# A change to a kernel

A Trainium2 kernel in raw Bass. Each change is traced through the code before it is run; then its result is given, and at the end why.

## The inputs

From the reference program:

~~~python
D_MODEL = 1024
BATCH = 1
SEQ = 512
DEPTH = 1
GRID_W = 64
CTX_LEN = 256
MIX_WIDTH = D_MODEL
POOL_WIDTH = MIX_WIDTH // 2
N_POOL_GROUPS = 4
POOL_GROUP_DIM = POOL_WIDTH // N_POOL_GROUPS
POOL_WINDOWS = (2, 4, 8, 16)
ATTN_WIDTH = MIX_WIDTH - POOL_WIDTH
N_HEADS = 8
HEAD_DIM = ATTN_WIDTH // N_HEADS
NA_KH = 8
NA_KW = 16
NA_QB = 16
NA_KB = 32
NA_NCB = GRID_W // NA_QB
D_FF = 4 * D_MODEL
N_MOD = 6
EPS = 1e-6
N_MEM = 256
MLA_HEADS = 4
QK_NOPE = 128
QK_ROPE = 64
QK_HEAD = QK_NOPE + QK_ROPE
V_HEAD = 128
Q_LORA = 384
KV_LORA = 256
ROPE_THETA = 10000.0
Q_BLOCK = 128
HG_HEADS = 4
HG_DK = 128
HG_DV = 128
HG_CHUNK = 64
MEM_HEADS = 4
MEM_HEAD_DIM = 128
MLA_WIDTH = MLA_HEADS * V_HEAD
HG_KWIDTH = HG_HEADS * HG_DK
HG_WIDTH = HG_HEADS * HG_DV
MEM_WIDTH = MEM_HEADS * MEM_HEAD_DIM
MIX_WIDTH_2 = MLA_WIDTH + HG_WIDTH + MEM_WIDTH
D_FF_2 = -(-8 * D_MODEL // (3 * 256)) * 256
IN_WIDTH = Q_LORA + KV_LORA + QK_ROPE + 2 * HG_KWIDTH + 2 * HG_WIDTH + MEM_WIDTH
def setup_inputs(seed=0):
    out = dict(first_inputs(seed))
    for name, value in second_inputs(seed + 1).items():
        if name != "x":
            out[name + "_2"] = value
    return out
def setup_inputs(seed=0):
    import zlib
    import numpy as np
    out = dict(_drawn_inputs(seed))
    spreads = {}
    factors = {'rpb': 8.0,
     'q_a_norm_2': 3.98,
     'mla_q_norm_2': 4.108,
     'mla_k_norm_2': 4.073,
     'hg_lb_logits_2': 8.0,
     'hg_out_norm_2': 4.307,
     'mem_q_norm_2': 3.57,
     'mla_out_norm_2': 3.622,
     'mem_out_norm_2': 3.83,
     'norm_ffn_2': 2.766}
    for name, (base, spread) in spreads.items():
        noise = np.random.default_rng([zlib.crc32(name.encode()), seed]).standard_normal(out[name].shape)
        drawn = base * np.exp(spread * noise) if base else spread * noise
        out[name] = __import__('jax').numpy.asarray(drawn.astype(out[name].dtype))
    for name, factor in factors.items():
        out[name] = (out[name] * factor).astype(out[name].dtype)
    return out
~~~

## The kernel

This version passes the check below. Parts that the changes do not touch are left out, as marked.

~~~python
from contextlib import ExitStack
import numpy as np
import concourse.bass as bass
from concourse import mybir
F32 = mybir.dt.float32
F32R = mybir.dt.float32r
U8 = mybir.dt.uint8
I32 = mybir.dt.int32
ALU = mybir.AluOpType
ACT = mybir.ActivationFunctionType
AX = mybir.AxisListType.X
EPS = 1e-6
NEG = -1e30
NRAW = 4
NHL = 3
AHEAD = 2
CB = 8
VEC = {}
def _vec_layout():
    at = 0
    for name, n in (("b_mod", 48), ("g_pre_mix", 8), ("g_post_mix", 8), ("g_pre_mlp", 8), ("g_post_mlp", 8),
                    ("pool_scale", 4), ("norm_mix_2", 8), ("norm_mem_2", 8), ("q_a_norm_2", 3),
                    ("kv_a_norm_2", 2), ("mla_q_n", 1), ("mla_q_r", 1), ("mla_k_n", 1), ("mla_k_r", 1),
                    ("lb0", 4), ("lb1", 4), ("hg_out_norm_2", 4), ("mem_q", 1), ("mem_k", 1),
                    ("mla_out_norm_2", 4), ("mem_out_norm_2", 4), ("norm_ffn_2", 8), ("cc", 16)):
        VEC[name] = (at, n)
        at += n
    return at
NVEC = _vec_layout()
O_ID, O_PERM, O_NA, O_CAUSAL, O_INVF, NCST = 0, 128, 256, 1024, 1152, 1153
def plan_weights():
    plan = []
    def tile(name, m, ks, raw=False):
        plan.extend((name, k, m, raw) for k in ks)
    def wide(name, m0, ks):
        plan.extend((name, k, m0 + j, False) for k in ks for j in range(4))
    for m in range(16):
        tile("w_mod", m, range(8), True)
    nxt = 16
    for m in range(12):
        tile("w_in", m, range(8))
        for _ in range(3 if m < 8 else 2):
            tile("w_mod", nxt, range(8), True)
            nxt += 1
    assert nxt == 48
    wide("w_in", 12, range(8))
    for m in range(8):
        tile("w_out", m, range(8))
    for half in range(2):
        for m in range(16):
            tile("w_mlp_in", 16 * half + m, range(8))
        for m in range(8):
            tile("w_mlp_out", m, range(16 * half, 16 * half + 16))
    for m in range(4):
        tile("w_mem_kv_2", m, range(8))
    wide("w_mem_kv_2", 4, range(8))
    for m in (22, 23, 24, 25):
        tile("w_in_2", m, range(8))
    for m in range(3):
        tile("w_in_2", m, range(8))
    for m in (4, 5, 0, 1, 2, 3):
        tile("w_uq_2", m, range(3))
    plan.extend([None] * 6)
    for m in range(3, 6):
        tile("w_in_2", m, range(8))
    for m in range(4):
        tile("w_ukv_2", m, range(2))
    wide("w_ukv_2", 4, range(2))
    for m in (6, 7, 8, 9, 10, 11, 12, 13, 18, 19, 20, 21):
        tile("w_in_2", m, range(8))
    wide("w_in_2", 14, range(8))
    for m in range(8):
        tile("w_out_2", m, range(12))
    for half in range(2):
        for m in range(11):
            tile("w_gate_2", 11 * half + m, range(8))
            tile("w_up_2", 11 * half + m, range(8))
        for m in range(8):
            tile("w_down_2", m, range(11 * half, 11 * half + 11))
    assert len(plan) % CB == 0
    for c in range(0, len(plan), CB):
        assert len({b[3] for b in plan[c:c + CB] if b}) == 1
    return plan
PLAN = plan_weights()
NCHUNK = len(PLAN) // CB
class Eng:
    def __init__(self, e, sem):
        self.e, self.sem, self.n, self.seen = e, sem, 0, {}
    def wait(self, *toks):
        for t in toks:
            if t is None:
                continue
            if isinstance(t, list):
                self.wait(*t)
                continue
            sem, val = t
            if self.seen.get(sem.name, 0) < val:
                self.e.wait_ge(sem, val)
                self.seen[sem.name] = val
    def sig(self, ins):
        self.n += 1
        ins.then_inc(self.sem, 1)
        return (self.sem, self.n)
class Slot:
    def __init__(self, ap):
        self.ap, self.free, self.held = ap, [], False
    def take(self):
        assert not self.held
        self.held = True
        return self.free
    def give(self, *toks):
        assert self.held
        self.held = False
        self.free = list(toks)
class Ring:
    def __init__(self, slots):
        self.slots, self.i = slots, 0
    def next(self):
        s = self.slots[self.i % len(self.slots)]
        self.i += 1
        return s
def build(nc, xt, xn, ctxt, memt, pos, wall, vec, cst, invc, hmask, rpbg, poolw, out, dbg=None):
    ctx = ExitStack()
    with ctx:
        uid = [0]
        def sb(stack, name, shape, dt=F32):
            uid[0] += 1
            return stack.enter_context(nc.sbuf_tensor(f"{name}_{uid[0]}", shape, dt))
        def sem(name):
            return ctx.enter_context(nc.semaphore(name))
        T = Eng(nc.tensor, sem("s_pe"))
        V = Eng(nc.vector, sem("s_dve"))
        A = Eng(nc.scalar, sem("s_act"))
        G = Eng(nc.gpsimd, sem("s_pool"))
        S = Eng(nc.sync, sem("s_sp"))
        def op(E, waits, ins):
            E.wait(*waits)
            return E.sig(ins(E.e))
        dsem = [0]
        def dma(E, waits, pairs):
            E.wait(*waits)
            dsem[0] += 1
            s = sem(f"s_dma{dsem[0]}")
            for dst, src in pairs:
                E.e.dma_start(dst, src).then_inc(s, 16)
            return (s, 16 * len(pairs))
        def view(ap, off, dims):
            return bass.AP(ap.tensor, ap.offset + off, [list(ap.ap[0])] + dims)
# ... lines 149 to 152 left out
        hH = sb(ctx, "hH", [128, 8, 512], F32R)
        hL = sb(ctx, "hL", [128, 8, 512], F32R)
        vecs = sb(ctx, "vecs", [128, NVEC])
        cs = sb(ctx, "cst", [128, NCST])
        ones = sb(ctx, "ones", [128, 128])
        eps = sb(ctx, "eps", [128, 1])
        mod = sb(ctx, "mod", [128, 48, 2])
        coef = sb(ctx, "coef", [128, 5, 8])
# ... lines 161 to 164 left out
        banks = [Slot(ctx.enter_context(nc.psum_tensor(f"bank{i}", [128, 512], F32))[:, :]) for i in range(8)]
        LIN = Ring(banks[0:4])
        SC = Ring(banks[4:7])
        PT = Ring(banks[2:4])
        OUTB = Ring(banks[0:2])
        STAT = banks[7]
        def vc(name, j=0):
            at = VEC[name][0] + j
            return vecs[:, at:at + 1]
        def vcs(name):
            at, n = VEC[name]
            return vecs[:, at:at + n]
        ident = cs[:, O_ID:O_ID + 128]
        perm = cs[:, O_PERM:O_PERM + 128]
        class Stream:
            def __init__(self):
                self.sems = [sem(f"s_raw{i}") for i in range(NRAW)]
                self.raw_free = [[] for _ in range(NRAW)]
                self.hl_free = [[] for _ in range(NHL)]
                self.loaded, self.ready, self.slot = {}, {}, {}
                self.issued = self.prepared = self.nsplit = self.at = 0
                self.last = [[] for _ in range(NCHUNK)]
            def is_raw(self, c):
                return PLAN[c * CB][3]
            def load(self, c):
                assert c == self.issued
                s = c % NRAW
                S.wait(*self.raw_free[s])
                nc.sync.dma_start(raw[s][:, :], wall[c]).then_inc(self.sems[s], 16)
                self.loaded[c] = (self.sems[s], 16 * (c // NRAW + 1))
                self.issued += 1
            def freed(self, c, toks):
                self.raw_free[c % NRAW] = toks
                self.freed_set.add(c)
                while self.issued < NCHUNK and (self.issued - NRAW) in self.freed_set:
                    self.load(self.issued)
            def begin(self):
                self.freed_set = set()
                for c in range(NRAW):
                    self.load(c)
            def prepare(self, c):
# ... lines 206 to 221 left out
                self.freed(c, [rounded, rest])
            def block(self, name, k, m, width=1):
                while PLAN[self.at] is None:
                    self.at += 1
                assert PLAN[self.at][:3] == (name, k, m), (PLAN[self.at], name, k, m)
                c, p = divmod(self.at, CB)
                self.at += width
                while self.prepared <= min(c + AHEAD, NCHUNK - 1) and self.can_prepare(c):
                    self.prepare(self.prepared)
                ends = self.at % CB == 0 or PLAN[self.at] is None
                lo, hi = p * 128, (p + width) * 128
                if self.is_raw(c):
                    return raw[c % NRAW][:, lo:hi], None, self.ready[c], c if ends else None
                h = self.slot[c]
                return wH[h][:, lo:hi], wL[h][:, lo:hi], self.ready[c], c if ends else None
            def can_prepare(self, c):
                p = self.prepared
                if p not in self.loaded:
                    assert p > c
                    return False
                if self.is_raw(p) or p == c:
                    return True
                return sum(not self.is_raw(x) for x in range(c, p + 1)) <= NHL
            def used(self, c, tok):
                if self.is_raw(c):
                    self.freed(c, [tok])
                else:
                    self.hl_free[self.slot[c]] = [tok]
        W = Stream()
        def products(o, w_h, w_l, x_h, x_l, first, last):
            nc.tensor.matmul(o, w_h, x_h, start=first, stop=False)
            nc.tensor.matmul(o, w_h, x_l, start=False, stop=False)
            return nc.tensor.matmul(o, w_l, x_h, start=False, stop=last)
        def linear(name, m, ks, xs, outs):
            tok = None
            for n, k in enumerate(ks):
                w_h, w_l, ready, ends = W.block(name, k, m)
                T.wait(ready)
                for x, o in zip(xs, outs):
                    x_h, x_l, xt_ = x(k)
                    T.wait(xt_)
                    mm = products(o, w_h, w_l, x_h, x_l, n == 0, n == len(ks) - 1)
                if ends is not None or n == len(ks) - 1:
                    tok = T.sig(mm)
                if ends is not None:
                    W.used(ends, tok)
            return tok
        def linear_rows(name, m0, ks, tiles, outs):
            for n, k in enumerate(ks):
                w_h, w_l, ready, ends = W.block(name, k, m0, 4)
                T.wait(ready)
                for x, o in zip(tiles, outs):
                    x_h, x_l, xt_ = x(k)
                    T.wait(xt_)
                    nc.tensor.matmul(o, x_h, w_h, start=n == 0, stop=False)
                    nc.tensor.matmul(o, x_h, w_l, start=False, stop=False)
                    mm = nc.tensor.matmul(o, x_l, w_h, start=False, stop=n == len(ks) - 1)
                if ends is not None or n == len(ks) - 1:
                    tok = T.sig(mm)
                if ends is not None:
                    W.used(ends, tok)
            return tok
        def rest_of(E, src, high, low, toks):
            return op(E, toks, lambda e: e.tensor_tensor(low, src, high.bitcast(F32), ALU.subtract))
        def split(src, high, low, toks, war=(), E1=None, E2=None):
            a = op(E1 or A, [*toks, *war],
                   lambda e: e.activation(high, src, ACT.Copy) if (E1 or A) is A else e.tensor_copy(high, src))
            b = rest_of(E2 or G, src, high, low, [*toks, a, *war])
            return [a, b]
        class Squares:
            def __init__(self, n, E=None):
                self.slot = acc.next()
                self.war = self.slot.take()
                self.n, self.tok, self.E = n, None, E or G
                self.ap = self.slot.ap[:, 0:n]
            def add(self, src, toks):
                if self.tok is None:
                    self.tok = op(A, [*toks, *self.war], lambda e: e.activation(self.ap, src, ACT.Square))
                    return self.tok
                t = tmp.next()
                war = t.take()
                q = t.ap[:, 0:self.n]
                a = op(A, [*toks, *war], lambda e: e.activation(q, src, ACT.Square))
                self.tok = op(self.E, [a, self.tok],
                              lambda e: e.tensor_tensor(self.ap, self.ap, q, ALU.add))
                t.give(self.tok)
                return a
        def inv_rms(parts, n, features):
            war = STAT.take()
            T.wait(*war)
            for i, (sq, rows, toks) in enumerate(parts):
                T.wait(*toks)
                mm = nc.tensor.matmul(STAT.ap[:, 0:n], ones[rows[0]:rows[1], :], sq,
                                      start=i == 0, stop=i == len(parts) - 1)
            summed = T.sig(mm)
            r = rsr.next()
            war = r.take()
            rs = r.ap[:, 0:n]
            ln = op(A, [summed, *war], lambda e: e.activation(rs, STAT.ap[:, 0:n], ACT.Ln,
                                                              bias=eps[:, 0:1], scale=1.0 / features))
            STAT.give(ln)
            ex = op(A, [ln], lambda e: e.activation(rs, rs, ACT.Exp, scale=-0.5))
            return r, rs, ex, summed
        def norm_tiles(srcs, rs, rs_tok, gain, dst, toks, war=(), shift=None):
            done = []
            for j, src in enumerate(srcs):
                t = tmp.next()
                tw = t.take()
                n = src.shape[-1]
                f = t.ap[:, 0:n]
                if shift is None:
                    a = op(V, [rs_tok, *toks[j], *tw], lambda e: e.scalar_tensor_tensor(
                        out=f, in0=src, scalar=gain(j), in1=rs, op0=ALU.mult, op1=ALU.mult))
                else:
                    a = op(V, [rs_tok, *toks[j], *tw], lambda e: e.tensor_tensor(f, src, rs, ALU.mult))
                    a = op(A, [a], lambda e: e.activation(f, f, ACT.Identity, bias=shift(j), scale=gain(j)))
                high, low = dst(j)
                if j % 2:
                    d = split(f, high, low, [a], war, V, G)
                else:
                    d = split(f, high, low, [a], war, A, V)
                t.give(*d)
                done.append(d)
            return done
        def attention(items, scale):
            P = Ring([Slot(sb(ast, "P", [128, 512])[:, :]) for _ in range(3)])
            PTs = Ring([Slot(sb(ast, "PTs", [128, 512])[:, :]) for _ in range(2)])
            st = [dict() for _ in items]
            def scores(i):
                it, b = items[i], SC.next()
                st[i]["bank"] = b
                T.wait(*b.take(), *it["toks"])
                for lhsT, rhs, c0, c1, first, last in it["s"]:
                    mm = nc.tensor.matmul(b.ap[:, c0:c1], lhsT, rhs, start=first, stop=last)
                st[i]["s"] = T.sig(mm)
            def softmax(i):
                it, b = items[i], st[i]["bank"]
                w = it["w"]
                ready = [st[i]["s"]]
                for c0, c1, term, tt in it["add"]:
                    o = b.ap[:, c0:c1]
                    if len(term.shape) == 3:
                        o = o.rearrange("p (a b) -> p a b", b=term.shape[-1])
                    ready = [op(V, [*ready, *tt], lambda e: e.tensor_tensor(o, o, term, ALU.add))]
                sm = small.next()
                war = sm.take()
                mx = op(V, [*ready, *war], lambda e: e.tensor_reduce(sm.ap[:, 0:1], b.ap[:, 0:w], AX, ALU.max,
                                                                     negate=True))
                if scale != 1.0:
                    mx = op(V, [mx], lambda e: e.tensor_scalar(sm.ap[:, 0:1], sm.ap[:, 0:1], scale, None,
                                                               ALU.mult))
                p = P.next()
                pw = p.take()
                ex = op(A, [mx, *pw], lambda e: e.activation(p.ap[:, 0:w], b.ap[:, 0:w], ACT.Exp,
                                                             bias=sm.ap[:, 0:1], scale=scale,
                                                             accum_out=sm.ap[:, 1:2]))
                b.give(ex, mx)
                rc = op(V, [ex], lambda e: e.reciprocal(sm.ap[:, 2:3], sm.ap[:, 1:2]))
                nm = op(G, [ex, rc], lambda e: e.tensor_scalar(p.ap[:, 0:w], p.ap[:, 0:w], sm.ap[:, 2:3],
                                                               None, ALU.mult))
                sm.give(nm, rc)
                st[i]["p"], st[i]["nm"] = p, nm
            def turn(i):
                it, p = items[i], st[i]["p"]
                w = it["w"]
                b = PT.next()
                T.wait(*b.take(), st[i]["nm"])
                for c in range(0, w, 128):
                    mm = nc.tensor.transpose(b.ap[:, c:c + 128], p.ap[:, c:c + 128], ident)
                tr = T.sig(mm)
                p.give(tr)
                q = PTs.next()
                qw = q.take()
                E = A if i % 2 else V
                cp = op(E, [tr, *qw], lambda e: e.activation(q.ap[:, 0:w], b.ap[:, 0:w], ACT.Copy)
                        if E is A else e.tensor_copy(q.ap[:, 0:w], b.ap[:, 0:w]))
                b.give(cp)
                st[i]["q"], st[i]["cp"] = q, cp
            def values(i):
                it, q = items[i], st[i]["q"]
                o, war = it["out"]()
                T.wait(st[i]["cp"], *war, *it["vtoks"])
                for n, v in enumerate(it["v"]):
                    mm = nc.tensor.matmul(o, v, q.ap[:, 128 * n:128 * n + 128], start=n == 0,
                                          stop=n == len(it["v"]) - 1)
                pv = T.sig(mm)
                q.give(pv)
                if it["after"]:
                    it["after"](pv)
            n = len(items)
            for i in range(n + 3):
                if i < n:
                    scores(i)
                    softmax(i)
                if 0 <= i - 2 < n:
                    turn(i - 2)
                if 0 <= i - 3 < n:
                    values(i - 3)
        t_vec = dma(S, [], [(vecs[:, :], vec)])
        st1 = ExitStack()
        hcH = sb(st1, "hcH", [128, 8, 256], F32R)
        hcL = sb(st1, "hcL", [128, 8, 256], F32R)
        xin = ExitStack()
        xq = sb(xin, "xq", [128, 8, 512])
        t_x = [dma(S, [], [(xq[:, 4 * i:4 * i + 4, :], xt[:, 4 * i:4 * i + 4, :])]) for i in range(2)]
        W.begin()
        t_cst = dma(A, [], [(cs[:, :], cst)])
        xc = sb(xin, "xc", [128, 8, 256])
        t_c = dma(A, [], [(xc[:, :, :], ctxt)])
        t_xn = dma(A, [], [(xT[:, :, :], xn)])
        t_one = op(V, [], lambda e: e.memset(ones[:, :], 1.0))
        t_eps = op(V, [], lambda e: e.memset(eps[:, :], EPS))
        T.wait(t_one)
        A.wait(t_eps)
        t_cc = op(A, [t_vec], lambda e: e.activation(vcs("cc"), vcs("cc"), ACT.Silu))
        nc.scalar.preload_act_table_set("natural_log_exp_and_others")
        V.wait(t_vec)
        G.wait(t_vec)
        cc = vcs("cc")
        def mod_tile(m, o):
            for k in range(8):
                w, _, ready, ends = W.block("w_mod", k, m)
                T.wait(ready, t_cc)
                mm = nc.tensor.matmul(o, w, cc[:, 2 * k:2 * k + 2], start=k == 0, stop=k == 7)
            tok = T.sig(mm)
            W.used(ends, tok)
            return tok
        def mod_out(m0, m1, b, tok):
            bm = vcs("b_mod")[:, m0:m1]
            return op(V, [tok], lambda e: e.tensor_tensor(
                mod[:, m0:m1, :], b.ap[:, 0:2 * (m1 - m0)].rearrange("p (m a) -> p m a", a=2),
                view(bm, 0, [[1, m1 - m0], [0, 2]]), ALU.add))
        sq = Squares(512, V)
        for j in range(8):
            sq.add(xq[:, j, :], [t_x[j // 4]])
        sqc = Squares(256, V)
        for j in range(8):
            sqc.add(xc[:, j, :], [t_c])
        r1, rs1, t_rs1, u1 = inv_rms([(sq.ap, (0, 128), [sq.tok])], 512, 1024)
        sq.slot.give(u1)
        r2, rs2, t_rs2, u2 = inv_rms([(sqc.ap, (0, 128), [sqc.tok])], 256, 1024)
        sqc.slot.give(u2)
        b = LIN.next()
        T.wait(*b.take())
        for m in range(16):
            tok = mod_tile(m, b.ap[:, 2 * m:2 * m + 2])
        t_mod = mod_out(0, 16, b, tok)
        b.give(t_mod)
        gp = vcs("g_pre_mix")
        t_co = op(V, [t_mod], lambda e: e.scalar_tensor_tensor(
            out=coef[:, 0, :], in0=mod[:, 8:16, 0], scalar=1.0, in1=gp, op0=ALU.add, op1=ALU.mult))
        t_co = op(V, [t_mod], lambda e: e.scalar_tensor_tensor(
            out=coef[:, 1, :], in0=mod[:, 8:16, 1], scalar=1.0, in1=gp, op0=ALU.add, op1=ALU.mult))
        A.wait(t_co)
        t_h = norm_tiles([xq[:, j, :] for j in range(8)], rs1, t_rs1, lambda j: coef[:, 0, j:j + 1],
                         lambda j: (hH[:, j, :], hL[:, j, :]), [[t_x[j // 4]] for j in range(8)],
                         shift=lambda j: mod[:, j, 0:1])
        r1.give(*t_h[-1], *t_h[-2])
        t_hc = norm_tiles([xc[:, j, :] for j in range(8)], rs2, t_rs2, lambda j: coef[:, 1, j:j + 1],
                          lambda j: (hcH[:, j, :], hcL[:, j, :]), [[t_c]] * 8,
                          shift=lambda j: mod[:, j, 1:2])
        r2.give(*t_hc[-1], *t_hc[-2])
        X = lambda k: (hH[:, k, :], hL[:, k, :], t_h[k])
        XC = lambda k: (hcH[:, k, :], hcL[:, k, :], t_hc[k])
        xin.close()
        stage = [(E.sem, E.n) for E in (V, A, G)]
        for E in (V, A, G):
# ... lines 489 to 494 left out
        vC = sb(st1, "vC", [128, 2, 512])
        pst = ExitStack()
        up = sb(pst, "up", [128, 4, 528])
        pa = Ring([Slot(sb(pst, "pa", [128, 528])[:, :]) for _ in range(2)])
        icn = sb(pst, "icn", [128, 4, 512])
        pw = sb(pst, "pw", [128, 4, 128])
        t_pw = dma(A, [], [(pw[:, :, :], poolw), (icn[:, :, :], invc.partition_broadcast(128))])
        t_pad = [op(G, [], lambda e: e.memset(up[:, :, 0:8], 0.0)),
                 op(G, [], lambda e: e.memset(up[:, :, 520:528], 0.0))]
        mb = banks[7]
        mb_m0 = 16
        nxt = 16
        t_mods = []
        T.wait(*mb.take())
        t_u, t_q, t_k = [], [], []
        for m in range(12):
            b = LIN.next()
            T.wait(*b.take())
            if m < 8:
                tok = linear("w_in", m, range(8), [X], [b.ap])
            else:
                b2 = LIN.next()
                T.wait(*b2.take())
                tok = linear("w_in", m, range(8), [X, XC], [b.ap, b2.ap[:, 0:256]])
# ... lines 519 to 523 left out
            elif m < 8:
                e_ = op(A, [tok], lambda e: e.activation(qT[:, m - 4, :], b.ap, ACT.Copy, scale=0.125))
                t_q.append(e_)
            else:
                e_ = op(A, [tok], lambda e: e.activation(kT[:, m - 8, :], b.ap, ACT.Copy))
                e2 = op(A, [tok], lambda e: e.activation(kcT[:, m - 8, :], b2.ap[:, 0:256], ACT.Copy))
                b2.give(e2)
                t_k.append([e_, e2])
            b.give(e_)
            for _ in range(3 if m < 8 else 2):
                tok = mod_tile(nxt, mb.ap[:, 2 * (nxt - mb_m0):2 * (nxt - mb_m0) + 2])
                nxt += 1
        t_mod2 = mod_out(16, 48, mb, tok)
        mb.give(t_mod2)
        vb = [banks[i] for i in (0, 1, 2, 3, 4, 5)]
        for b in vb:
            T.wait(*b.take())
        tl = [lambda k, i=i: (hH[:, k, 128 * i:128 * i + 128], hL[:, k, 128 * i:128 * i + 128], t_h[k])
              for i in range(4)]
        tl += [lambda k, i=i: (hcH[:, k, 128 * i:128 * i + 128], hcL[:, k, 128 * i:128 * i + 128], t_hc[k])
               for i in range(2)]
        t_proj = linear_rows("w_in", 12, range(8), tl, [b.ap for b in vb])
        t_v = []
        for i, b in enumerate(vb):
            dst = vE[:, i, :] if i < 4 else vC[:, i - 4, :]
            E = A if i % 2 else V
            e_ = op(E, [t_proj], lambda e: e.activation(dst, b.ap, ACT.Copy) if E is A
                    else e.tensor_copy(dst, b.ap))
            b.give(e_)
            t_v.append(e_)
        t_vo = dma(G, t_v[0:4], [(vO[64 * h:64 * h + 64, i, :], vE[64 - 64 * h:128 - 64 * h, i + h, :])
                                 for i in range(3) for h in range(2)])
        t_mix = [None] * 8
        for g, w in enumerate((2, 4, 8, 16)):
            cur, cw, L, step = up[:, g, :], [t_u[g], *t_pad], 528, 1
# ... lines 559 to 575 left out
            t2 = op(G, [t1], lambda e: e.tensor_tensor(t.ap, t.ap, up[:, g, 8:520], ALU.subtract))
            b = LIN.next()
            T.wait(*b.take(), t2, t_pw)
            tok = T.sig(nc.tensor.matmul(b.ap, pw[:, g, :], t.ap, start=True, stop=True))
            t.give(tok)
            t = tmp.next()
            e_ = op(A, [tok, *t.take()], lambda e: e.activation(t.ap, b.ap, ACT.Copy, scale=vc("pool_scale", g)))
            b.give(e_)
            d = split(t.ap, hH[:, g, :], hL[:, g, :], [e_], [t_proj])
            t.give(*d)
            t_mix[g] = d
        pst.close()
        stage = [(E.sem, E.n) for E in (T, V, A, G)]
        for E in (V, A, G):
            E.wait(*stage)
        ast = ExitStack()
        bra = Ring([Slot(sb(ast, "bra", [128, 720])) for _ in range(2)])
        bms = Ring([Slot(sb(ast, "bms", [128, 3, 256])) for _ in range(2)])
        bsem = sem("s_bias")
        bias_n = [0]
        BM = {}
        def bias(h):
            s = bra.next()
            G.wait(*s.take())
            for i in range(16):
                nc.gpsimd.dma_start(s.ap[8 * i:8 * i + 8, 0:713],
                                    bass.AP(rpbg.tensor, rpbg.offset + 945 * h + 15 * i, [[1, 8], [1, 713]])
                                    ).then_inc(bsem, 16)
            bias_n[0] += 256
            t_ld = (bsem, bias_n[0])
            m = bms.next()
            war = m.take()
            toks = []
            for n, j0 in enumerate((16, 8, 0)):
                src = s.ap[:, :].rearrange("p (j f) -> p j f", f=15)[:, 16 - j0:48 - j0, 0:8][:, ::-1, ::-1]
                toks.append(op(V, [t_ld, t_cst, *war], lambda e: e.tensor_tensor(
                    m.ap[:, n, :].rearrange("p (j f) -> p j f", f=8), src,
                    cs[:, O_NA + 256 * n:O_NA + 256 * n + 256].rearrange("p (j f) -> p j f", f=8), ALU.add)))
            s.give(*toks)
            BM[h] = (m, toks)
        items = []
        KS = (0, 64, 192, 256)
        state = {}
        for h in range(8):
            r0 = 64 * (h % 2)
            for nb in range(4):
                ks = KS[nb]
                s_ = [(qT[r0:r0 + 64, h // 2, 128 * nb:128 * nb + 128], kT[r0:r0 + 64, h // 2, ks:ks + 256],
                       0, 256, True, True),
                      (qT[r0:r0 + 64, h // 2, 128 * nb:128 * nb + 128], kcT[r0:r0 + 64, h // 2, :],
                       256, 512, True, True)]
                src = [(vE, ks // 128 + i) if ks % 128 == 0 else (vO, (ks - 64) // 128 + i) for i in range(2)]
                v_ = [a[:, i, 64 * h:64 * h + 64] for a, i in src]
                v_ += [vC[:, i, 64 * h:64 * h + 64] for i in range(2)]
                def out_(h=h, nb=nb, r0=r0):
                    war = []
                    if h % 2 == 0 and nb == 0:
                        state["o"] = OUTB.next()
                        war = state["o"].take()
                    return state["o"].ap[r0:r0 + 64, 128 * nb:128 * nb + 128], war
                def after_(pv, h=h, nb=nb):
                    if h % 2 == 0 or nb < 3:
                        return
                    b = state["o"]
                    t = tmp.next()
                    e_ = op(A, [pv, *t.take()], lambda e: e.activation(
                        t.ap.rearrange("p (r c) -> p c r", c=64), b.ap.rearrange("p (c r) -> p c r", r=8),
                        ACT.Copy))
                    b.give(e_)
                    d = split(t.ap, hH[:, 4 + h // 2, :], hL[:, 4 + h // 2, :], [e_], [t_proj])
                    t.give(*d)
                    t_mix[4 + h // 2] = d
                items.append(dict(s=s_, toks=[t_q[h // 2], *t_k[h // 2], t_cst], w=512, v=v_,
                                  vtoks=[*t_v, t_vo], out=out_, after=after_,
                                  add=None, h=h, n=(0, 1, 1, 2)[nb]))
        class Adds:
            def __init__(self, it, last):
                self.it, self.last = it, last
            def __iter__(self):
                h, n = self.it["h"], self.it["n"]
                if h not in BM:
                    bias(h)
                m, toks = BM[h]
                yield 0, 256, m.ap[:, n, :], toks
                if self.last:
                    m.give((V.sem, V.n))
        for i, it in enumerate(items):
            it["add"] = Adds(it, i % 4 == 3)
        attention(items, 1.0)
        ast.close()
        st1.close()
        def linear_out(name, ks, xs, dst, war):
            sq = Squares(512)
            toks = []
            for m in range(8):
                b = LIN.next()
                T.wait(*b.take())
                tok = linear(name, m, ks, [xs], [b.ap])
                e_ = op(A, [tok, *war], lambda e: e.activation(dst[:, m, :], b.ap, ACT.Copy))
                e2 = sq.add(b.ap, [tok])
                b.give(e_, e2)
                toks.append([e_])
            return toks, sq
        def add_norm(y, toks, sq, c, t_res):
            r, rs, t_rs, u = inv_rms([(sq.ap, (0, 128), [sq.tok])], 512, 1024)
            sq.slot.give(u)
            done = []
            for j in range(8):
                a = op(V, [t_rs, *toks[j]], lambda e: e.scalar_tensor_tensor(
                    out=y[:, j, :], in0=y[:, j, :], scalar=coef[:, c, j:j + 1], in1=rs, op0=ALU.mult,
                    op1=ALU.mult))
                done.append([op(V if j % 2 else G, [a, *t_res[j]],
                                lambda e: e.tensor_tensor(xT[:, j, :], xT[:, j, :], y[:, j, :], ALU.add))])
            r.give(a)
            return done
        st2 = ExitStack()
        y = sb(st2, "y", [128, 8, 512])
        stage = [(E.sem, E.n) for E in (T, V, A, G)] + [t_vo]
        for E in (T, V, A, G):
            E.wait(*stage)
        t_cg = op(V, [t_mod2], lambda e: e.tensor_tensor(coef[:, 2, :], mod[:, 16:24, 0], vcs("g_post_mix"), ALU.mult))
        t_cg = op(V, [t_mod2], lambda e: e.scalar_tensor_tensor(
            out=coef[:, 3, :], in0=mod[:, 32:40, 0], scalar=1.0, in1=vcs("g_pre_mlp"), op0=ALU.add, op1=ALU.mult))
        t_cg = op(V, [t_mod2], lambda e: e.tensor_tensor(coef[:, 4, :], mod[:, 40:48, 0], vcs("g_post_mlp"), ALU.mult))
        V.wait(t_cg)
        A.wait(t_cg)
        MX = lambda k: (hH[:, k, :], hL[:, k, :], t_mix[k])
        t_y, sq = linear_out("w_out", range(8), MX, y, [])
        t_wo = (T.sem, T.n)
        t_r = add_norm(y, t_y, sq, 2, [[t_xn]] * 8)
        def residual_norm(t_r, gain, shift, war, n=512):
            sq = Squares(512, V)
            for j in range(8):
                sq.add(xT[:, j, :], t_r[j])
            r, rs, t_rs, u = inv_rms([(sq.ap, (0, 128), [sq.tok])], 512, 1024)
            sq.slot.give(u)
            t = norm_tiles([xT[:, j, :] for j in range(8)], rs, t_rs, gain,
                           lambda j: (hH[:, j, :], hL[:, j, :]), t_r, war, shift)
            r.give(*t[-1], *t[-2])
            return t
        t_h = residual_norm(t_r, lambda j: coef[:, 3, j:j + 1], lambda j: mod[:, 24 + j, 0:1], [t_wo])
        bH = sb(st2, "bH", [128, 16, 512], F32R)
        bL = sb(st2, "bL", [128, 16, 512], F32R)
        t_b = [[] for _ in range(16)]
        t_free = []
        X = lambda k: (hH[:, k, :], hL[:, k, :], t_h[k])
        for half in range(2):
            for m in range(16):
                b = LIN.next()
                T.wait(*b.take())
                tok = linear("w_mlp_in", 16 * half + m, range(8), [X], [b.ap])
# ... lines 727 to 733 left out
            XB = lambda k: (bH[:, k - 16 * half, :], bL[:, k - 16 * half, :], t_b[k - 16 * half])
# ... lines 735 to 762 left out
        for E in (T, V, A, G, S):
# ... lines 764 to 769 left out
        X = lambda k: (hH[:, k, :], hL[:, k, :], t_h[k])
        XT = [lambda k, i=i: (hH[:, k, 128 * i:128 * i + 128], hL[:, k, 128 * i:128 * i + 128], t_h[k])
              for i in range(4)]
        def project(name, m, ks, xs, n=512):
            b = LIN.next()
            T.wait(*b.take())
            return b, linear(name, m, ks, [xs], [b.ap[:, 0:n]])
        def head_norm(dst, b, tok, gain, n, war=()):
            e_ = op(A, [tok, *war], lambda e: e.activation(dst, b.ap[:, 0:n], ACT.Copy))
            t = tmp.next()
            s_ = op(A, [tok, *t.take()], lambda e: e.activation(t.ap[:, 0:n], b.ap[:, 0:n], ACT.Square))
            b.give(e_, s_)
            r, rs, t_rs, u = inv_rms([(t.ap[:, 0:n], (0, 128), [s_])], n, 128)
            t.give(u)
            d = op(V, [t_rs, e_], lambda e: e.scalar_tensor_tensor(out=dst, in0=dst, scalar=gain, in1=rs,
                                                                   op0=ALU.mult, op1=ALU.mult))
            r.give(d)
            return d
        def group_out(o4, toks, gain, m0):
            sq = Squares(512, V)
            for j in range(4):
                sq.add(o4[:, j, :], toks[j])
            r, rs, t_rs, u = inv_rms([(sq.ap, (0, 128), [sq.tok])], 512, 512)
            sq.slot.give(u)
            t = norm_tiles([o4[:, j, :] for j in range(4)], rs, t_rs, lambda j: vc(gain, j),
                           lambda j: (mix[m0][0][:, j, :], mix[m0][1][:, j, :]), toks)
            r.give(*t[-1], *t[-2])
            t_m[m0:m0 + 4] = t
# ... lines 798 to 800 left out
        ast = sm_
# ... lines 802 to 806 left out
        sq = Squares(256, V)
# ... lines 808 to 814 left out
        XM = lambda k: (hmH[:, k, :], hmL[:, k, :], t_hm[k])
        XMT = [lambda k, i=i: (hmH[:, k, 128 * i:128 * i + 128], hmL[:, k, 128 * i:128 * i + 128], t_hm[k])
# ... lines 817 to 824 left out
        tok = linear_rows("w_mem_kv_2", 4, range(8), XMT, [b.ap for b in vb])
# ... lines 826 to 832 left out
        for E in (V, A, G):
# ... lines 834 to 842 left out
            def out_(m=m):
                def f(nb):
                    war = []
                    if nb == 0:
                        st["o"] = OUTB.next()
                        war = st["o"].take()
                    return st["o"].ap[:, 128 * nb:128 * nb + 128], war
                return f
            def after_(nb):
                def f(pv):
                    if nb < 3:
                        return
                    b = st["o"]
                    e_ = op(A, [pv], lambda e: e.activation(o4[:, m, :], b.ap, ACT.Copy))
                    b.give(e_)
                    tl[m] = [e_]
                return f
            return out_(), after_
        t_oM = [None] * 4
        items = []
# ... lines 863 to 874 left out
        for E in (T, V, A, G, S):
# ... lines 876 to 879 left out
        ast = sl
# ... lines 881 to 885 left out
        war = [tp[0].take(), tp[1].take()]
# ... lines 887 to 889 left out
        TWO_PI = 6.283185307179586
# ... lines 891 to 893 left out
        MAGIC = 12582912.0
        LIM = 3.1415925
# ... lines 896 to 910 left out
        nc.scalar.preload_act_table_set("natural_log_exp_and_others")
        def rope(dst, tok):
            b = LIN.next()
            T.wait(*b.take(), tok, t_cst)
            sw = T.sig(nc.tensor.matmul(b.ap, perm, dst, start=True, stop=True))
            t = tmp.next()
            x1 = op(V, [sw, t_sin, *t.take()], lambda e: e.tensor_tensor(t.ap, b.ap, sinT[:, :], ALU.mult))
            b.give(x1)
            x2 = op(V, [sw, t_cos], lambda e: e.tensor_tensor(dst, dst, cosT[:, :], ALU.mult))
            x3 = op(V, [x1, x2], lambda e: e.tensor_tensor(dst, dst, t.ap, ALU.add))
            t.give(x3)
            return x3
# ... lines 923 to 942 left out
        CQ = lambda k: (cH[:, k, :], cL[:, k, :], t_c[k])
# ... lines 944 to 970 left out
        for E in (V, A, G):
# ... lines 972 to 979 left out
        CK = lambda k: (cH[:, k, :], cL[:, k, :], t_c[k])
        b, tok = project("w_in_2", 5, range(8), X)
# ... lines 982 to 1003 left out
        tok = linear_rows("w_ukv_2", 4, range(2),
                          [lambda k, i=i: (cH[:, k, 128 * i:128 * i + 128], cL[:, k, 128 * i:128 * i + 128], t_c[k])
                           for i in range(4)], [b.ap for b in vb])
# ... lines 1007 to 1013 left out
        for E in (V, A, G):
# ... lines 1015 to 1017 left out
        items = []
# ... lines 1019 to 1034 left out
        for E in (T, V, A, G, S):
# ... lines 1036 to 1087 left out
        tok = t_proj = linear_rows("w_in_2", 14, range(8), XT, [b.ap for b in vb])
# ... lines 1089 to 1094 left out
        PX = Ring([Slot(sb(sg, "PX", [128, 2, 512])) for _ in range(1)])
        AA = Ring([Slot(sb(sg, "AA", [128, 512])) for _ in range(2)])
        EE = Ring([Slot(sb(sg, "EE", [128, 512])) for _ in range(3)])
        KX = Ring([Slot(sb(sg, "KX", [128, 512])) for _ in range(1)])
        SS = Ring([Slot(sb(sg, "SS", [128, 3, 128])) for _ in range(1)])
# ... lines 1100 to 1108 left out
            def level(l, lhs, rhs, toks):
                b = LIN.next()
                T.wait(*b.take(), *toks)
                for c in range(4):
                    mm = nc.tensor.matmul(b.ap[:, 128 * c:128 * c + 128], lhs[:, 128 * c:128 * c + 128],
                                          rhs[:, 128 * c:128 * c + 128], start=True, stop=True)
                tok = T.sig(mm)
                t = op(V, [tok, t_a, t_hm8], lambda e: e.copy_predicated(four(aa.ap[:, :]), msk(l), four(b.ap)))
                b.give(t)
                return tok, t
# ... lines 1119 to 1193 left out
        for E in (T, V, A, G, S):
# ... lines 1195 to 1197 left out
        MM = lambda k: (mix[k // 4 * 4][0][:, k % 4, :], mix[k // 4 * 4][1][:, k % 4, :], t_m[k])
# ... lines 1199 to 1206 left out
        for E in (V, A, G):
# ... lines 1208 to 1211 left out
        X = lambda k: (hH[:, k, :], hL[:, k, :], t_h[k])
# ... lines 1213 to 1215 left out
        for half in range(2):
# ... lines 1217 to 1227 left out
            XB = lambda k: (bH[:, k - 11 * half, :], bL[:, k - 11 * half, :], t_b[k - 11 * half])
# ... lines 1229 to 1267 left out
def _feature_major(a):
    return np.ascontiguousarray(a.T.reshape(-1, 128, a.shape[0]).transpose(1, 0, 2))
def _columns(v):
    return np.ascontiguousarray(v).reshape(-1, 128).T
# ... lines 1272 to 1283 left out
    mats.update(w_in_2=w2, w_uq_2=uq, w_ukv_2=ukv)
# ... lines 1285 to 1303 left out
    rpbg = np.ascontiguousarray(rp[:, ::-1, ::-1]).reshape(8, 945)
# ... lines 1305 to 1311 left out
def kernel(**inputs):
    import concourse.bacc as bacc
    from concourse.bass_utils import run_bass_kernel_spmd as run
    nc = bacc.Bacc("TRN2", target_bir_lowering=False, num_devices=1)
    arrays = _arrays({k: np.asarray(v) for k, v in inputs.items()})
    aps = {k: nc.dram_tensor(f"in_{k}", a.shape, mybir.dt.from_np(a.dtype), kind="ExternalInput").ap()
           for k, a in arrays.items()}
    out = nc.dram_tensor("out_x", (128, 8, 512), F32, kind="ExternalOutput").ap()
    build(nc, *aps.values(), out)
    r = run(nc, [{f"in_{k}": a for k, a in arrays.items()}], core_ids=[0])
    y = r.results[0]["out_x"]
    return np.ascontiguousarray(y.transpose(1, 0, 2).reshape(1024, 512).T)[None]
~~~

## The check

Each version is built for the chip and then run in the instruction-level simulator with its race detector on. The run must end, and the outputs must be finite and agree with the reference within bounds. A version can fail by a data race, a semaphore race, a deadlock, NaN or inf, wrong values, a read of memory that it has not written, or a refusal by the build. The simulator fills memory that was never written with NaN and refuses most reads of bytes that still belong to an earlier tile. The race detector takes semaphore waits and drains, with what follows from them, as order. Queue order serves between TensorE's matmuls and transposes, except in the row-tile case below; on another engine it does not order a compute instruction's write after an earlier compute instruction's read, whatever the distance. It also counts as data races, when nothing orders them, two engines on one PSUM bank and 32-partition quadrant, reads included; two matmuls from different row tiles of one tiling mode into one bank and quadrant; and two Pool instructions in which different Q7 cores both read or both write the same 16 partitions, the cores being counted from each operand's start partition. A wait on an engine's compute instruction covers its earlier compute instructions. Most reads of SBUF or PSUM bytes last written under another tensor's name are refused, padding included.

## Change 1, to the kernel above

~~~diff
--- before.py
+++ after.py
@@ -36,16 +36,20 @@
         plan.extend((name, k, m0 + j, False) for k in ks for j in range(4))
     for m in range(16):
         tile("w_mod", m, range(8), True)
-    nxt = 16
+    late = iter([(sec, k) for sec in range(2, 6) for k in range(8)])
+    def mod_rows():
+        sec, k = next(late)
+        plan.extend(("w_mod", k, 8 * sec + j, True) for j in range(8))
     for m in range(12):
         tile("w_in", m, range(8))
-        for _ in range(3 if m < 8 else 2):
-            tile("w_mod", nxt, range(8), True)
-            nxt += 1
-    assert nxt == 48
+        mod_rows()
     wide("w_in", 12, range(8))
+    for _ in range(16):
+        mod_rows()
     for m in range(8):
         tile("w_out", m, range(8))
+        if m < 4:
+            mod_rows()
     for half in range(2):
         for m in range(16):
             tile("w_mlp_in", 16 * half + m, range(8))
@@ -248,6 +252,31 @@
                 else:
                     self.hl_free[self.slot[c]] = [tok]
         W = Stream()
+        macc = sb(ctx, "macc", [128, 1024])
+        late = dict(n=0, tok=None, war=None, out=[None] * 6)
+        cc = vcs("cc")
+        def mod_rows():
+            sec, k = 2 + late["n"] // 8, late["n"] % 8
+            late["n"] += 1
+            w, _, ready, ends = W.block("w_mod", k, 8 * sec, 8)
+            ck = cc[:, 2 * k:2 * k + 1]
+            if k == 0:
+                t = op(V, [ready, t_cc, late["war"]], lambda e: e.tensor_scalar(macc[:, :], w, ck, None, ALU.mult))
+            else:
+                t = op(V, [ready, late["tok"]], lambda e: e.scalar_tensor_tensor(
+                    out=macc[:, :], in0=w, scalar=ck, in1=macc[:, :], op0=ALU.mult, op1=ALU.add))
+            late["tok"] = t
+            W.used(ends, t)
+            if k == 7:
+                T.wait(*STAT.take(), t)
+                for j in range(8):
+                    mm = nc.tensor.matmul(STAT.ap[:, j:j + 1], macc[:, 128 * j:128 * j + 128], ones[:, 0:1],
+                                          start=True, stop=True)
+                late["war"] = T.sig(mm)
+                d = op(V, [late["war"]], lambda e: e.tensor_tensor(
+                    mod[:, 8 * sec:8 * sec + 8, 0], STAT.ap[:, 0:8], vcs("b_mod")[:, 8 * sec:8 * sec + 8], ALU.add))
+                STAT.give(d)
+                late["out"][sec] = d
         def products(o, w_h, w_l, x_h, x_l, first, last):
             nc.tensor.matmul(o, w_h, x_h, start=first, stop=False)
             nc.tensor.matmul(o, w_h, x_l, start=False, stop=False)
@@ -343,7 +372,7 @@
                 t.give(*d)
                 done.append(d)
             return done
-        def attention(items, scale):
+        def attention(items, scale, tick=None):
             P = Ring([Slot(sb(ast, "P", [128, 512])[:, :]) for _ in range(3)])
             PTs = Ring([Slot(sb(ast, "PTs", [128, 512])[:, :]) for _ in range(2)])
             st = [dict() for _ in items]
@@ -377,7 +406,7 @@
                                                              accum_out=sm.ap[:, 1:2]))
                 b.give(ex, mx)
                 rc = op(V, [ex], lambda e: e.reciprocal(sm.ap[:, 2:3], sm.ap[:, 1:2]))
-                nm = op(G, [ex, rc], lambda e: e.tensor_scalar(p.ap[:, 0:w], p.ap[:, 0:w], sm.ap[:, 2:3],
+                nm = op(V, [ex, rc], lambda e: e.tensor_scalar(p.ap[:, 0:w], p.ap[:, 0:w], sm.ap[:, 2:3],
                                                                None, ALU.mult))
                 sm.give(nm, rc)
                 st[i]["p"], st[i]["nm"] = p, nm
@@ -392,7 +421,7 @@
                 p.give(tr)
                 q = PTs.next()
                 qw = q.take()
-                E = A if i % 2 else V
+                E = A if i % 4 else V
                 cp = op(E, [tr, *qw], lambda e: e.activation(q.ap[:, 0:w], b.ap[:, 0:w], ACT.Copy)
                         if E is A else e.tensor_copy(q.ap[:, 0:w], b.ap[:, 0:w]))
                 b.give(cp)
@@ -417,6 +446,8 @@
                     turn(i - 2)
                 if 0 <= i - 3 < n:
                     values(i - 3)
+                if tick:
+                    tick(i)
         t_vec = dma(S, [], [(vecs[:, :], vec)])
         st1 = ExitStack()
         hcH = sb(st1, "hcH", [128, 8, 256], F32R)
@@ -437,7 +468,6 @@
         nc.scalar.preload_act_table_set("natural_log_exp_and_others")
         V.wait(t_vec)
         G.wait(t_vec)
-        cc = vcs("cc")
         def mod_tile(m, o):
             for k in range(8):
                 w, _, ready, ends = W.block("w_mod", k, m)
@@ -457,14 +487,14 @@
         sqc = Squares(256, V)
         for j in range(8):
             sqc.add(xc[:, j, :], [t_c])
+        b = LIN.next()
+        T.wait(*b.take())
+        for m in range(16):
+            tok = mod_tile(m, b.ap[:, 2 * m:2 * m + 2])
         r1, rs1, t_rs1, u1 = inv_rms([(sq.ap, (0, 128), [sq.tok])], 512, 1024)
         sq.slot.give(u1)
         r2, rs2, t_rs2, u2 = inv_rms([(sqc.ap, (0, 128), [sqc.tok])], 256, 1024)
         sqc.slot.give(u2)
-        b = LIN.next()
-        T.wait(*b.take())
-        for m in range(16):
-            tok = mod_tile(m, b.ap[:, 2 * m:2 * m + 2])
         t_mod = mod_out(0, 16, b, tok)
         b.give(t_mod)
         gp = vcs("g_pre_mix")
@@ -501,11 +531,6 @@
         t_pw = dma(A, [], [(pw[:, :, :], poolw), (icn[:, :, :], invc.partition_broadcast(128))])
         t_pad = [op(G, [], lambda e: e.memset(up[:, :, 0:8], 0.0)),
                  op(G, [], lambda e: e.memset(up[:, :, 520:528], 0.0))]
-        mb = banks[7]
-        mb_m0 = 16
-        nxt = 16
-        t_mods = []
-        T.wait(*mb.take())
         t_u, t_q, t_k = [], [], []
         for m in range(12):
             b = LIN.next()
@@ -530,11 +555,7 @@
                 b2.give(e2)
                 t_k.append([e_, e2])
             b.give(e_)
-            for _ in range(3 if m < 8 else 2):
-                tok = mod_tile(nxt, mb.ap[:, 2 * (nxt - mb_m0):2 * (nxt - mb_m0) + 2])
-                nxt += 1
-        t_mod2 = mod_out(16, 48, mb, tok)
-        mb.give(t_mod2)
+            mod_rows()
         vb = [banks[i] for i in (0, 1, 2, 3, 4, 5)]
         for b in vb:
             T.wait(*b.take())
@@ -589,29 +610,36 @@
         for E in (V, A, G):
             E.wait(*stage)
         ast = ExitStack()
-        bra = Ring([Slot(sb(ast, "bra", [128, 720])) for _ in range(2)])
+        bra = Ring([Slot(sb(ast, "bra", [128, 2, 720])) for _ in range(2)])
         bms = Ring([Slot(sb(ast, "bms", [128, 3, 256])) for _ in range(2)])
-        bsem = sem("s_bias")
+        bsem = [sem("s_bias0"), sem("s_bias1")]
         bias_n = [0]
         BM = {}
+        loaded = {}
+        def bias_load(g):
+            r = bra.next()
+            A.wait(*r.take())
+            for i in range(16):
+                nc.scalar.dma_start(r.ap[8 * i:8 * i + 8, :, 0:713],
+                                  bass.AP(rpbg.tensor, rpbg.offset + 1890 * g + 15 * i, [[1, 8], [945, 2], [1, 713]])
+                                  ).then_inc(bsem[g % 2], 16)
+            loaded[g] = (r, (bsem[g % 2], 256 * (g // 2 + 1)))
         def bias(h):
-            s = bra.next()
-            G.wait(*s.take())
-            for i in range(16):
-                nc.gpsimd.dma_start(s.ap[8 * i:8 * i + 8, 0:713],
-                                    bass.AP(rpbg.tensor, rpbg.offset + 945 * h + 15 * i, [[1, 8], [1, 713]])
-                                    ).then_inc(bsem, 16)
-            bias_n[0] += 256
-            t_ld = (bsem, bias_n[0])
+            if h == 0:
+                bias_load(0)
+            s, t_ld = loaded[h // 2]
+            if h % 2 == 0 and h < 6:
+                bias_load(h // 2 + 1)
             m = bms.next()
             war = m.take()
             toks = []
             for n, j0 in enumerate((16, 8, 0)):
-                src = s.ap[:, :].rearrange("p (j f) -> p j f", f=15)[:, 16 - j0:48 - j0, 0:8][:, ::-1, ::-1]
+                src = s.ap[:, h % 2, :].rearrange("p (j f) -> p j f", f=15)[:, 16 - j0:48 - j0, 0:8][:, ::-1, ::-1]
                 toks.append(op(V, [t_ld, t_cst, *war], lambda e: e.tensor_tensor(
                     m.ap[:, n, :].rearrange("p (j f) -> p j f", f=8), src,
                     cs[:, O_NA + 256 * n:O_NA + 256 * n + 256].rearrange("p (j f) -> p j f", f=8), ALU.add)))
-            s.give(*toks)
+            if h % 2:
+                s.give(*toks)
             BM[h] = (m, toks)
         items = []
         KS = (0, 64, 192, 256)
@@ -661,10 +689,10 @@
                     m.give((V.sem, V.n))
         for i, it in enumerate(items):
             it["add"] = Adds(it, i % 4 == 3)
-        attention(items, 1.0)
+        attention(items, 1.0, lambda i: mod_rows() if i % 2 == 0 and i < 32 else None)
         ast.close()
         st1.close()
-        def linear_out(name, ks, xs, dst, war):
+        def linear_out(name, ks, xs, dst, war, tick=None):
             sq = Squares(512)
             toks = []
             for m in range(8):
@@ -675,6 +703,8 @@
                 e2 = sq.add(b.ap, [tok])
                 b.give(e_, e2)
                 toks.append([e_])
+                if tick:
+                    tick(m)
             return toks, sq
         def add_norm(y, toks, sq, c, t_res):
             r, rs, t_rs, u = inv_rms([(sq.ap, (0, 128), [sq.tok])], 512, 1024)
@@ -693,15 +723,16 @@
         stage = [(E.sem, E.n) for E in (T, V, A, G)] + [t_vo]
         for E in (T, V, A, G):
             E.wait(*stage)
-        t_cg = op(V, [t_mod2], lambda e: e.tensor_tensor(coef[:, 2, :], mod[:, 16:24, 0], vcs("g_post_mix"), ALU.mult))
-        t_cg = op(V, [t_mod2], lambda e: e.scalar_tensor_tensor(
+        MX = lambda k: (hH[:, k, :], hL[:, k, :], t_mix[k])
+        t_y, sq = linear_out("w_out", range(8), MX, y, [], lambda m: mod_rows() if m < 4 else None)
+        t_wo = (T.sem, T.n)
+        t_cg = op(V, late["out"][2:], lambda e: e.tensor_tensor(coef[:, 2, :], mod[:, 16:24, 0], vcs("g_post_mix"),
+                                                               ALU.mult))
+        t_cg = op(V, [], lambda e: e.scalar_tensor_tensor(
             out=coef[:, 3, :], in0=mod[:, 32:40, 0], scalar=1.0, in1=vcs("g_pre_mlp"), op0=ALU.add, op1=ALU.mult))
-        t_cg = op(V, [t_mod2], lambda e: e.tensor_tensor(coef[:, 4, :], mod[:, 40:48, 0], vcs("g_post_mlp"), ALU.mult))
+        t_cg = op(V, [], lambda e: e.tensor_tensor(coef[:, 4, :], mod[:, 40:48, 0], vcs("g_post_mlp"), ALU.mult))
         V.wait(t_cg)
         A.wait(t_cg)
-        MX = lambda k: (hH[:, k, :], hL[:, k, :], t_mix[k])
-        t_y, sq = linear_out("w_out", range(8), MX, y, [])
-        t_wo = (T.sem, T.n)
         t_r = add_norm(y, t_y, sq, 2, [[t_xn]] * 8)
         def residual_norm(t_r, gain, shift, war, n=512):
             sq = Squares(512, V)
~~~

### Trace

1. The hunks in order.
 - `plan_weights`: late `w_mod` chunks become eight m blocks of one k (12 after `w_in` tiles, 16 after the wide `w_in`, 4 inside `w_out`).
 - New `macc` [128,1024] F32, dict `late`, early `cc`, and `mod_rows`, which uses V, T and STAT (bank 7).
 - `attention`: gains `tick`; `nm` moves from G to V; the PTs copy uses A for three items in four.
 - Start: the local `cc` goes, and 16 `mod_tile` calls come before the two `inv_rms`.
 - `w_in` loop: the bank 7 block and `t_mod2` go; `mod_rows()` is called per m.
 - Bias: `bra` becomes [128,2,720], with two semaphores and loads from the scalar queue per pair of heads.
 - Ticks are passed to the first attention and to `linear_out`; the `t_cg` ops move after `linear_out`.

2. Does the plan match the calls? `late` in the plan yields 4*8 = 32 rows, and 12+16+4 = 32 rows are taken. Calls: 12 in the `w_in` loop; `i % 2 == 0 and i < 32` gives i = 0, 2, ..., 30, which is 16; `m < 4` gives 4. Rows 0-7 are sec 2, row 11 is sec 3 k 3, row 12 (first attention tick) is sec 3 k 4, row 27 is sec 5 k 3, and row 31 is sec 5 k 7. Both sides go sec-major, k-minor, so the assertion in `block` holds. Nothing calls `W.block` between the wide `w_in` and the attention.

3. Chunk alignment: 16 initial raw chunks, then an 8-block `w_in` tile and an 8-block row alternate; the wide part is 32 blocks. Each row starts at p = 0, so `lo, hi` are 0 and 1024, and `ends` is c. The replaced late blocks also numbered 32*8 = 256, so later alignment is unchanged.

4. Can the stream run out of loaded chunks over 16 raw ones in a row? At `block` of chunk c, chunk c-1 has gone through `W.used(ends, t)`, so every chunk below c is freed and c+3 is issued. `prepared` reaches c+2 at most. At the last attention rows the ahead chunks are a `w_out` tile and a row; at most `NHL` split chunks lie in [c,p], and a reused split slot belongs to a chunk before c, whose T token is in `hl_free`. The body of `prepare` is partly left out; its interface is not changed.

5. Is raw memory reloaded while V still reads it? `W.used(ends, t)` gives the V token, and `load` does `S.wait(*self.raw_free[s])` before the DMA. V waits `ready` before reading. The next increment of that raw semaphore therefore follows V's wait, so the threshold is not met by a foreign increment.

6. `macc` trips. k = 0 writes by `tensor_scalar` after `ready, t_cc, late["war"]`. k = 1 to 7 wait on `late["tok"]`, V's own previous token, which matters because the DVE page of the Trainium skill says that its drain does not make a read-after-write safe. At k = 7 T waits on t and reads `macc`. The next sec's k = 0 waits on `late["war"]`, the last of the eight matmuls, which closes the WAR. First trip: war is None and nothing has touched `macc`. All operands are F32 in SBUF from partition 0. `cc` is written by A under `t_cc`, on which V has waited since row 0.

7. Is the arithmetic the same? Partition p holds row 128k+p of the weight. `macc[p, col]` sums w*cc over k, and a matmul with lhsT `macc[:,128j..]` and `ones[:, 0:1]` sums over p into output partition col. That is column 0 of the former product. Column 1 was used only for the context: `mod[:, 8:16, 1]` and `mod[:, j, 1:2]` with j < 8, both from the first 16 tiles. No printed read needs column 1 of 16..47.

8. Bank 7. Eight matmuls each use `start=True` on one column. Could a later start destroy an earlier column? The PSUM page says that first_mm clears bits, not data, and no column accumulates again. V reads [128,8] after `late["war"]`, then `STAT.give(d)`. The next taker waits on d. During attention the rings use banks 0-6, so bank 7 is alone; `linear_out` uses LIN 0-3. `inv_rms` takes STAT only between complete `mod_rows` calls, so the held assertion never fires.

9. The early reorder: LIN bank 0 is taken once as before, and both `Squares` slots stay held until `u1`, `u2`. `mod_out` still waits on tok. Every token waited on is emitted earlier in program text, so no cycle forms.

10. `nm` on V: it waits on `ex` (A wrote p) and `rc`. T's transposes wait on `nm`. For the next use of `sm`, mx waits on `nm, rc`, and A's accumulator write waits on mx, so WAR on column 1 holds. G loses its waits on `ex`; the printed G ops in `split` carry a, the source tokens and `t_proj` themselves, and the stage before st2 lists T, V, A and G. The copy with `E = A if i % 4 else V` waits on `tr, *qw` on either engine.

11. Bias ring by hand: h = 0 loads g = 0 (slot 0) and g = 1 (slot 1). h = 1 gives slot 0. h = 2 loads g = 2 into slot 0, not held. h = 3 gives slot 1; h = 4 loads g = 3; h = 6 loads nothing. Thresholds: g 0 and 1 are 256, g 2 and 3 are 512, with 16 DMAs of 16 each. Could g = 2 increments satisfy V's wait at 256? A waits on the V tokens of h = 1 first, and these come after V's wait. Bounds: 5670+225+7+945+712 = 7559, last of 7560. The read reaches 47*15+7 = 712, inside the 713 written.

12. Does the first scalar-queue load overwrite pool buffers in use? A waits on `stage` with T, V, A and G before `bias_load`. T waited on `t_pw`, so that DMA has landed. On release, all four loads have been waited on by V before st2 reuses the space.

13. `t_cg`: the first op waits on the four tokens `late["out"][2:]`; the next two V ops follow that wait. `A.wait(t_cg)` covers the shifts at `mod[:, 24 + j, 0:1]`, and both waits precede `add_norm`. All four entries are filled, since row 31 is emitted at m = 3 of `linear_out`.

14. Space: `macc` adds 4096 bytes throughout, and `bra` adds 2*2880 = 5760 in attention. The MLP stage of the first block holds y 16 KiB and bH, bL 64 KiB beside the permanent tensors. The first attention holds about 54 KiB in st1 and 27 KiB in ast, which with the permanent ones looks to be under 208 KiB. In the hg stage, rings of one slot hint at tight space, but its allocations are mostly left out and no total can be formed.

15. Weighing: no ordering fault, wrong index or unwritten read was found. The riskiest new access is V's read of raw chunks and reuse of `macc`, closed by `W.used(ends, t)` and `late["war"]`. What remains is the 4 KiB of permanent space in stages not printed. The forecast is a pass.

Verdict before the run: it passes the check (chance of passing: 79 in 100).

### Result

The version passed the check.

## Why change 1 passed

A near version failed with a data race:

~~~text
RaceCondition: Single-core race (core 0)
READ(up_45) without proper synchronization with prior op WRITE(bra_50) that updates s_bias0 to 16, but this READ only waited on s_bias0 >= 0. The prior op is SDMA packets on HWDGE queue of SP (qSPDynamicHW) engines 0,1,2,3,4,5,6,7 (#51 on engine 0).
Prior Instruction I-1424 :  SP DMACopy out=[dt.float32@bra_50_set:[[1440, 8], [720, 2], [1, 713]]] in=[dt.float32@in_rpbg_set:[[1, 8], [945, 2], [1, 713]]] queue=qSPDynamicHW mode=Copy oob_is_err=True cce_op=AluOpType.bypass single_packet=False ant_dge_precooked=True  update:S[s_bias0]+=16
[cut]
~~~

From that version to this one:

~~~diff
--- before.py
+++ after.py
@@ -619,7 +619,7 @@
         def bias_load(g):
             r = bra.next()
-            S.wait(*r.take())
+            A.wait(*r.take())
             for i in range(16):
-                nc.sync.dma_start(r.ap[8 * i:8 * i + 8, :, 0:713],
+                nc.scalar.dma_start(r.ap[8 * i:8 * i + 8, :, 0:713],
                                   bass.AP(rpbg.tensor, rpbg.offset + 1890 * g + 15 * i, [[1, 8], [945, 2], [1, 713]])
                                   ).then_inc(bsem[g % 2], 16)
~~~

The riskiest place is the new home of the bias loads. `pst.close()` frees `up`, and `bra`, allocated from `ast` after it, can lie on the same bytes. A DMA into `bra` must therefore be issued only after the pooling reads of `up` have finished. The order comes from `stage = [(E.sem, E.n) for E in (T, V, A, G)]` and `for E in (V, A, G): E.wait(*stage)`. A waits there, and `nc.scalar.dma_start` is issued from A, so the loads follow those reads.

The near version differs only in `S.wait(*r.take())` and `nc.sync.dma_start`. S is not in that loop, and the first `r.take()` returns an empty list, so no wait tied the first loads to the last pooling reads of `up`; S's other waits shown before them, on `raw_free`, are for the weight stream. The message names this pair: READ(up_45) against WRITE(bra_50) from `qSPDynamicHW`, with "only waited on s_bias0 >= 0". The reader is not printed as an instruction; likely it is a G op such as the subtract that reads `up[:, g, 8:520]`. In the kernel before the change the loads stood on G, which is in the loop.

The deciding rule is the message's demand for synchronization between the two accesses. The DMA page adds that a semaphore wait happens on the issuing sequencer before dispatch, so the issuing engine's waits are the ones that count.

On a chip. No chip run of this version is shown, and a pass in the simulator leaves that open.

The trace in hindsight. The forecast was right. Step 12 decided it: "A waits on `stage` with T, V, A and G before `bias_load`", and here A issues the loads; the near version issued them from S, which lacked such a wait. The trace did not remark that S is absent from that loop. The recounts hold: 32 rows, thresholds 256 and 512, last index 7559 of 7560, `bra` growth 5760 bytes. Step 4 leaned on `prepare`, which is partly left out. Step 14 leaned on unprinted shapes and guessed at tight space in the hg stage; the pass settles that the build found room for `macc`.

To carry over. When a DMA moves to another issuing engine and its destination may reuse the bytes of a closed scope, check that this very engine is in the loop that waits for the old scope's readers, since a fresh slot's free list carries no wait.
